# A change to a kernel

A Trainium2 kernel in raw Bass. Each change is traced through the code before it is run; then its result is given, and at the end why.

## The inputs

From the reference program:

~~~python
D_MODEL = 1024
BATCH = 1
SEQ = 512
DEPTH = 4
DEC_BATCH = 8
DEC_SEQ = 8
PAST_LEN = 1024
PAGE_SIZE = 128
N_MIXERS = 3
N_GMLP_LAYERS = (DEPTH + 2) // 3
N_CONV_LAYERS = (DEPTH + 1) // 3
N_MLA_LAYERS = DEPTH // 3
ALPHA = (2.0 * DEPTH) ** 0.25
BETA = (8.0 * DEPTH) ** -0.25
LN_EPS = 1e-5
RMS_EPS = 1e-6
GMLP_DIM = 2 * D_MODEL
GMLP_GROUPS = 8
GMLP_CHUNK = 128
CONV_WIDTH = 31
MLA_HEADS = 8
MLA_Q_RANK = 384
MLA_KV_RANK = 256
MLA_NOPE = 128
MLA_ROPE = 64
MLA_V = 128
ROPE_THETA = 10000.0
Q_BLOCK = 128
MLA_SCALE = (MLA_NOPE + MLA_ROPE) ** -0.5
FFN_DIM = ((8 * D_MODEL + 3 * 256 - 1) // (3 * 256)) * 256
kernel_name = 'hybrid_gmlp_conformer_mla_adaln_deepnorm_step'
~~~

The reference program's inputs, by name, type and shape:

~~~text
x_prompt: float32 [1, 512, 1024]
x_sample: float32 [8, 8, 1024]
cache_ckv: float32 [1, 80, 128, 256]
cache_krope: float32 [1, 80, 128, 64]
state_conv: float32 [1, 8, 30, 1024]
page_table: int32 [8, 8]
c_prompt: float32 [1, 1024]
c_sample: float32 [8, 1024]
ada_w: float32 [4, 1024, 6144]
ada_b: float32 [4, 6144]
ln_mix_g: float32 [4, 1024]
ln_mix_b: float32 [4, 1024]
ln_ffn_g: float32 [4, 1024]
ln_ffn_b: float32 [4, 1024]
ffn_w_gate: float32 [4, 1024, 2816]
ffn_w_up: float32 [4, 1024, 2816]
ffn_w_down: float32 [4, 2816, 1024]
gmlp_w_in: float32 [2, 1024, 4096]
gmlp_ln_g: float32 [2, 2048]
gmlp_ln_b: float32 [2, 2048]
gmlp_w_s: float32 [2, 8, 128, 128]
gmlp_b_s: float32 [2, 8, 128]
gmlp_w_out: float32 [2, 2048, 1024]
conv_w_pw1: float32 [1, 1024, 2048]
conv_b_pw1: float32 [1, 2048]
conv_w_dw: float32 [1, 31, 1024]
conv_b_dw: float32 [1, 1024]
conv_ln_g: float32 [1, 1024]
conv_ln_b: float32 [1, 1024]
conv_w_pw2: float32 [1, 1024, 1024]
conv_b_pw2: float32 [1, 1024]
mla_w_down: float32 [1, 1024, 704]
mla_g_q: float32 [1, 384]
mla_g_kv: float32 [1, 256]
mla_w_uq: float32 [1, 384, 1536]
mla_w_uk: float32 [1, 256, 8, 128]
mla_w_uv: float32 [1, 256, 8, 128]
mla_w_o: float32 [1, 1024, 1024]
~~~

## The kernel

This version passes the check below. Parts that the changes do not touch are left out, as marked.

~~~python
from contextlib import ExitStack, contextmanager
import numpy as np
import concourse.bass as bass
from concourse import mybir
F32 = mybir.dt.float32
F32R = mybir.dt.float32r
I32 = mybir.dt.int32
ACT = mybir.ActivationFunctionType
ALU = mybir.AluOpType
AX = mybir.AxisListType
P = 128
D = 1024
KT = D // P
SEQ = 512
DEC_B, DEC_T = 8, 8
NS = DEC_B * DEC_T
TOK = SEQ + NS
HALF = TOK // 2
HP = SEQ - HALF
TT = 5
DEPTH = 4
NC = 1 + DEC_B
ADA_M = 6 * KT
FFN = 2816
# ... lines 25 to 30 stand in the diff
DOWN = QR + KVR + ROPE
PAGES, PAGE = 8, 128
PAST = PAGES * PAGE
R = HEADS * DEC_T
ALPHA = (2.0 * DEPTH) ** 0.25
LN_EPS, RMS_EPS = 1e-5, 1e-6
SCALE = (NOPE + ROPE) ** -0.5
# ... lines 38 to 43 stand in the diff
class Tally:
    def __init__(self, start=0):
        self.v = start
        self.n = start
    def up(self, k=1):
        self.v = self.v + k
        self.n += k
        return self.v
@contextmanager
def rolled(eng, trips, *steps):
    starts = [(t, s, t.v, t.n) for t, s in steps]
    if trips == 1:
        yield 0
        for t, s, v, n in starts:
            assert t.n == n + s
        return
    with eng.Fori(0, trips) as i:
        for t, s, v, n in starts:
            t.v = i * s + v
        yield i
    for t, s, v, n in starts:
        assert t.n == n + s, (t.n, n, s)
        t.v, t.n = v + trips * s, n + trips * s
# ... lines 67 to 73 stand in the diff
    return slice(h * HALF, (h + 1) * HALF)
def trunk(nc, A, O):
    ctx = ExitStack()
    with ctx:
        def sem(name):
            return ctx.enter_context(nc.semaphore(name))
        top = [-(-nc.sbuf_base // 64) * 64]
        def at(name, shape, dt, offset):
            return nc.alloc_sbuf_tensor_at(name, shape, dt, offset=offset)
# ... lines 83 to 87 left out
        def sb(name, shape, dt=F32):
# ... lines 89 to 103 left out
        ident = sb("ident", [P, P])
        ones = sb("ones", [P, P])
        xa = sb("xa", [P, KT, TOK])
        par = sb("par", [P, C_END])
        cs = sb("cs", [P, 2 * DEPTH, KT, NC])
        cb = sb("cb", [P, 2 * DEPTH, KT, NC])
# ... lines 110 to 115 left out
        w_raw = sb("w_raw", [P, RAW, UNIT])
        w_hi = sb("w_hi", [P, SLOTS, UNIT], F32R)
        w_lo = sb("w_lo", [P, SLOTS, UNIT], F32R)
        HB = 2 * KT * TOK * 4
# ... lines 120 to 125 stand in the diff
        LNB = 4 * TOK * 8
        ln_at = region(LNB)
# ... lines 128 to 133 left out
        hf = lp("hf", [P, 2, HALF])
# ... lines 135 to 161 left out
        full = sp2("full", [P, 2, FULL])
        yc = sp2("yc", [P, KT, TOK])
        stT = sp2("stT", [P, KT, DEC_B * CTX])
        snew = sp2("snew", [P, 2, NS])
        wdT = sp2("wdT", [P, KT, CW])
        st_p = sp2("st_p", [CTX, D])
        st_s = sp2("st_s", [NS, D])
# ... lines 169 to 175 stand in the diff
        qrT = sp3("qrT", [P, HEADS // 2, TOK])
        uv = at("uv", [P, 2, D], F32, qr_at)
        qas = sp3("qas", [P, 2, DEC_B, HEADS, DEC_T])
        ml = Place(ln_at, LNB, "mla-ln")
        ckv = ml("ckv", [P, TT, KVR])
# ... lines 181 to 191 left out
        pg = ms("pg", [P, PAGES, KVR])
        pgr = ms("pgr", [P, PAGES, ROPE])
        pgT = ms("pgT", [P, 2, PAST])
        pgrT = ms("pgrT", [ROPE, PAST])
# ... lines 196 to 200 left out
        spT = mq("spT", [P, PAGES + 1, HEADS * DEC_T])
        scx = at("scx", [HEADS * DEC_T, KVR], F32, mq.at)
# ... lines 203 to 206 left out
        rtab = ma("rtab", [P, TT, ROPE])
        gqk = ma("gqk", [P, QR + KVR])
        ssq = ma("ssq", [P, TT, 2])
# ... lines 210 to 215 stand in the diff
        pb = ctx.enter_context(nc.psum_tensor("pb", [P, 8, 512], F32))
# ... lines 217 to 222 stand in the diff
        split_free = sem("split_free")
        acc_ready = sem("acc_ready")
        acc_free = sem("acc_free")
        aux_ready = sem("aux_ready")
        aux_free = sem("aux_free")
        coef_ready = sem("coef_ready")
        n_ready = sem("n_ready")
        hf_ready = sem("hf_ready")
        h_ready = sem("h_ready")
        xa_ready = sem("xa_ready")
        a_ready = sem("a_ready")
        sq_ready = sem("sq_ready")
# ... lines 235 to 243 left out
        gb_full = [sem(f"gb_full{i}") for i in range(2)]
        vn_ready = sem("vn_ready")
# ... lines 246 to 251 stand in the diff
        mla_in = sem("mla_in")
        kv_ready = sem("kv_ready")
# ... lines 254 to 259 left out
        p_ready = sem("p_ready")
        pt_ready = sem("pt_ready")
# ... lines 262 to 268 stand in the diff
        yo_ready = sem("yo_ready")
        y_out = [sem(f"y_out{i}") for i in range(2)]
        pool_passed, pe_passed, act_passed = [sem(n + "_passed") for n in ("pool", "pe", "act")]
        out_done = sem("out_done")
        def settle(eng, passed):
            eng.sem_inc(passed, 1)
        def one(t, m, cols=slice(None)):
            if isinstance(m, int):
                return t[:, m, cols]
            return t[:, bass.ds(m, 1), cols].rearrange("p a n -> p (a n)")
# ... lines 279 to 285 left out
        def one1(t, m, off):
            return t[:, off + m:off + m + 1] if isinstance(m, int) else t[:, bass.ds(m + off, 1)]
# ... lines 288 to 318 left out
        def _(sp):
# ... lines 320 to 335 left out
            for dst, src in loads:
                sp.dma_start(dst, src).then_inc(const_in, 16)
            units = Tally()
# ... lines 339 to 355 stand in the diff
                    per = [0, 0]
                    for u, srcs in enumerate(units_of(0)):
                        per[(units.n + u) % RAW] += 16 * len(srcs)
                    with rolled(sp, trips, (units, n), (arrived[0], per[0]), (arrived[1], per[1]), *steps) as i:
                        for u, srcs in enumerate(units_of(i)):
                            if before_unit:
                                before_unit(i, u)
                            sp.wait_ge(split_full, units.v + 1)
# ... lines 364 to 374 left out
            for l in range(DEPTH):
# ... lines 376 to 413 left out
                else:
                    segs = list(mla_units(j))
                    sp.wait_ge(h_ready, 16 * t + 9)
                    sp.dma_start(rtab[:], A["c_rope"]).then_inc(mla_in, 16)
                    sp.dma_start(gqk[:, 0:QR], A["mla_g_q"][j].partition_broadcast(P)).then_inc(mla_in, 16)
                    sp.dma_start(gqk[:, QR:], A["mla_g_kv"][j].partition_broadcast(P)).then_inc(mla_in, 16)
# ... lines 420 to 423 left out
                    stream(segs[0:3])
                    sp.wait_ge(pt_in, 16)
                    sp.wait_ge(sc_ready, 1)
# ... lines 427 to 441 stand in the diff
                    stream(segs[3:4])
                    a_n.up(16)
                stream(ffn_units(l))
                a_n.up(2 * FFN // P)
            for tt in range(TT):
                sp.wait_ge(yo_ready, tt + 1)
                dst = (O["y_prompt"][0, tt * P:(tt + 1) * P, :] if tt < 4
                       else O["y_sample"].rearrange("b t d -> (b t) d"))
                sp.dma_start(dst, yo[0:dst.shape[0], tt % 2, :]).then_inc(y_out[tt % 2], 16)
# ... lines 451 to 454 left out
                sp.wait_ge(vo_done[n], VOUTS * 16 + 16)
            sp.wait_ge(kv_out, 64)
# ... lines 457 to 466 stand in the diff
                    for u, srcs in enumerate(units_of(0)):
# ... lines 468 to 474 stand in the diff
                            pool.wait_ge(raw_full[r], arrived[r].v)
                            pool.wait_ge(split_free, units.v + 1)
                            settle(pool, pool_passed)
                            nc.gpsimd.tensor_scalar(w_hi[:, s, 0:w], w_raw[:, r, 0:w], 1.0, 1.0, ALU.mult, ALU.mult)
                            pool.drain()
                            nc.gpsimd.tensor_tensor(w_lo[:, s, 0:w], w_raw[:, r, 0:w],
# ... lines 481 to 490 stand in the diff
                slots = [(U.n + n) % SLOTS for n in range(k)]
                U.up(k)
                return slots
            def mm(out, lhsT, rhs, start, stop):
                return nc.tensor.matmul(out, lhsT, rhs, start=start, stop=stop)
            def flush(k):
                pe.drain().then_inc(split_free, k)
            def acc_bank():
                pe.wait_ge(acc_free, G.v + 1)
                return G.n % BANKS
            def aux_bank():
                pe.wait_ge(aux_free, X.v + 1)
                return BANKS + X.n % BANKS
            def product(out, ks, w_at, m_hi, m_lo, w_moves=False):
                n = len(ks)
                for q, k in enumerate(ks):
                    s, cols = w_at(k)
# ... lines 508 to 527 left out
            def transposes(parts):
                b = aux_bank()
                settle(pe, pe_passed)
                for n, (c0, src) in enumerate(parts):
                    rows, cols = src.shape
                    last = nc.tensor.transpose(pb[0:cols, b, c0:c0 + rows], src, ident[0:rows, 0:rows])
                last.then_inc(aux_ready, 1)
                X.up()
# ... lines 536 to 552 left out
            def gate_up(count, wait_h):
                with rolled(pe, count // 2, (U, 4), (G, 8)):
                    for m in range(2):
                        s_a, s_b = take_units(2)
                        for h in range(2):
                            for s in (s_a, s_b):
                                half_product(s, KT, h, (h_hi, h_lo), wait_h)
# ... lines 560 to 562 left out
            for n, rows in enumerate((P, DEPTH * ADA_M - P, P, C_END - C_PW1)):
                transposes([(0, stage[0:rows, n, :])])
            for tt in range(TT):
                rows = P if tt < 4 else NS
# ... lines 567 to 592 stand in the diff
                            last = nc.tensor.transpose(pb[:, b, i * NC:(i + 1) * NC], ada_row[:, c, i * P:(i + 1) * P],
                                                       ident[0:NC, 0:NC])
                        last.then_inc(aux_ready, 1)
                        X.up()
            def gmlp(l):
                t = 2 * l
                with rolled(pe, 2, (U, 8), (G, 20)):
                    for gg in range(4):
                        slots = take_units(2)
                        for tt in range(TT):
                            pe.wait_ge(h_ready, 16 * t + (8 if tt < 2 else 16))
# ... lines 604 to 639 left out
            def conv(l):
# ... lines 641 to 645 left out
                FR = Tally()
                with rolled(pe, 4, (U, 4), (G, 8), (X, 4), (FR, 2)):
                    for m in range(2):
                        s_a, s_b = take_units(2)
                        for h in range(2):
                            for s in (s_a, s_b):
# ... lines 652 to 660 stand in the diff
                stats()
            def tok_major(chunks, kts, hi, lo, waits):
                for slots_of, n, nslots in chunks:
                    slots = take_units(nslots)
                    for tt in range(TT):
                        if waits is not None:
                            pe.wait_ge(h_ready, waits + (8 if tt < 2 else 16))
# ... lines 668 to 674 left out
            def mla(l):
# ... lines 676 to 740 left out
                for n in range(NA):
# ... lines 742 to 744 left out
                    for kb in range(n // HEADS + 1):
                        last = nc.tensor.transpose(pb[:, 6 + n % 2, kb * P:(kb + 1) * P],
                                                   pexp[:, n % 2, kb * P:(kb + 1) * P], ident[:])
                    last.then_inc(pt_ready, 1)
                    if n + 2 < NA:
                        scores(n + 2)
# ... lines 751 to 764 stand in the diff
                        b = aux_bank()
                        o = pb[0:R, b, 0:k1 - k0]
                        for c in range(2):
                            mm(o, qas[:, c, b_].rearrange("p h t -> p (h t)"), kc[:, c, k0:k1], c == 0, False)
# ... lines 769 to 786 stand in the diff
                for h in range(HEADS):
                    for hf_ in range(2):
                        b = acc_bank()
                        for c in range(2):
                            last = mm(pb[:, b, 0:HALF], uv[:, c, h * P:(h + 1) * P], qaT[:, c, h, half_cols(hf_)],
                                      c == 0, c == 1)
                        last.then_inc(acc_ready, 1)
# ... lines 794 to 815 left out
        def _(act):
# ... lines 817 to 821 left out
            def apply(t):
                for h in range(2):
# ... lines 824 to 828 left out
                    def residual(m):
                        act.wait_ge(h_ready, n + m + 1)
                        fn(xa[:, m, half_cols(h)], xa[:, m, half_cols(h)], ACT.Identity,
                           scale=ag[:, t, m:m + 1], bias=ab[:, t, m:m + 1]).then_inc(xa_ready, 1)
                    w = HALF if h == 0 else HP
                    for m in range(KT):
# ... lines 835 to 842 stand in the diff
            def final():
                t = 2 * DEPTH
                for h in range(2):
# ... lines 846 to 848 left out
                    for m in range(KT):
                        act.wait_ge(n_ready, 16 * t + 8 * h + m + 1)
                        fn(xa[:, m, half_cols(h)], xa[:, m, half_cols(h)], ACT.Identity,
                           scale=ag[:, t, m:m + 1], bias=ab[:, t, m:m + 1]).then_inc(xa_ready, 1)
# ... lines 853 to 908 left out
            def conv(l):
                YC = Tally()
                def squares(i):
                    for m in range(2):
                        act.wait_ge(yc_ready, YC.up())
                        for h in range(2):
                            act.wait_ge(q_done, Q.v + 1)
                            settle(act, act_passed)
                            fn(sqt[:, h, :], one(yc, i * 2 + m, half_cols(h)), ACT.Square).then_inc(sq_ready, 1)
# ... lines 918 to 920 left out
                act.dma_start(O["new_conv_prompt"][0, 0], st_p[:]).then_inc(out_done, 16)
                act.dma_start(O["new_conv_sample"][0, :, CTX - DEC_T:, :], st_s[:]).then_inc(out_done, 16)
                for h in range(2):
                    act.wait_ge(var_ready, SV.up())
                    fn(rstd[:, half_cols(h)], rstd[:, half_cols(h)], ACT.Sqrt, bias=epsl[:, 0:1]
                       ).then_inc(std_ready, 1)
# ... lines 927 to 934 stand in the diff
                G.up(15)
                act.wait_ge(d_ready, 1)
# ... lines 937 to 941 left out
                for n, width in enumerate((QR, KVR)):
                    last = fn(ssq[:, :, n], ssq[:, :, n], ACT.Sqrt, scale=1.0 / width, bias=epsl[:, 1:2])
                last.then_inc(ssq_ready, 1)
# ... lines 945 to 963 left out
                for n in range(NA):
# ... lines 965 to 968 left out
                    if n >= 2:
                        act.wait_ge(acc_ready, G.v - 1)
# ... lines 971 to 973 left out
                for b in range(DEC_B):
                    act.wait_ge(nm_ready, NA + b + 1)
                    for q in range(3):
                        k0, k1 = (q * 512, (q + 1) * 512) if q < 2 else (PAST, PAST + P)
                        fn(sp_[:, k0:k1], pb[0:R, SAMPLE_BANK(b, q), 0:k1 - k0], ACT.Exp, scale=SCALE,
                           bias=satt[:, 0:1], accum_out=satt[:, 1 + q:2 + q])
                    act.drain().then_inc(se_ready, 1)
                G.up(2 * HEADS)
                KA.up(16)
                down(True)
            apply(0)
            for l in range(DEPTH):
# ... lines 986 to 996 left out
        def _(dve):
            v = nc.vector
            G, X, SG = Tally(), Tally(), Tally()
            ST, SQ, GB = Tally(), Tally(), [Tally(), Tally()]
            def aux():
                dve.wait_ge(aux_ready, X.v + 1)
                b = BANKS + X.n % BANKS
                X.up()
                return b
            def split(hi, lo, src):
                v.tensor_copy(hi, src)
                dve.drain()
                return v.tensor_tensor(lo, src, hi.bitcast(F32), ALU.subtract)
# ... lines 1010 to 1022 left out
            for tt in range(TT):
                n = P if tt < 4 else NS
                for q in range(2):
                    v.tensor_copy(xa[:, 4 * q:4 * q + 4, tt * P:tt * P + n],
                                  pb[:, aux(), :].rearrange("p (m t) -> p m t", m=4)[:, :, 0:n]
                                  ).then_inc(aux_free, 1)
            v.memset(ag[:, 0, :], ALPHA)
            v.memset(ab[:, 0, :], 0.0)
            def ln_rows(kind, l):
                c0 = C_LN + 32 * kind + KT * l
                return par[:, c0:c0 + KT]
            for l in range(DEPTH):
# ... lines 1035 to 1040 stand in the diff
                                        par[:, bass.ds(i * 8 + (c * 4 + ADA_M * l), 4)].unsqueeze(2)
                                        .to_broadcast([P, 4, NC]), ALU.add).then_inc(aux_free, 1)
                dve.drain()
                part = [mod[:, KT * n:KT * (n + 1), :] for n in range(6)]
                for n in range(2):
                    t = 2 * l + n
                    shift, scale, g = part[3 * n:3 * n + 3]
                    v.tensor_copy(gate[:, t], g)
                    if t:
                        gain, bias = [ln_rows(2 * (1 - n) + e, l - 1 + n).unsqueeze(2).to_broadcast([P, KT, NC])
# ... lines 1051 to 1081 left out
            def apply(t):
                for h in range(2):
# ... lines 1084 to 1086 left out
                    for m in range(KT):
                        if t and m + 1 < KT:
                            normalise(xa[:, m + 1, half_cols(h)], half_cols(h), n_ready)
                        if h:
# ... lines 1091 to 1093 left out
                            dve.drain()
                            v.tensor_tensor(o, bt(xa[:, m, SEQ:TOK]), sc, ALU.mult)
# ... lines 1096 to 1103 stand in the diff
                    statistics(h)
                    for m in range(KT):
# ... lines 1106 to 1110 left out
            def add_sums(y, h):
                v.tensor_tensor(s_sum[:, half_cols(h)], s_sum[:, half_cols(h)], y, ALU.add)
                dve.wait_ge(sq_ready, SQ.up())
                v.tensor_tensor(s_sq[:, half_cols(h)], s_sq[:, half_cols(h)], sqt[:, h, :], ALU.add
                                ).then_inc(q_done, 1)
# ... lines 1116 to 1156 left out
            def gmlp(l):
# ... lines 1158 to 1182 left out
                for ph in range(2):
                    with rolled(dve, 2, (G, 8), (X, 8), (SG, 8), (GB[0], 48), (GB[1], 48), (VO, 16)) as i:
                        for gg in range(2):
# ... lines 1186 to 1196 left out
                            for mt in range(2):
# ... lines 1198 to 1206 left out
                                for h in range(2):
# ... lines 1208 to 1216 left out
                                    split(one(a_hi, m, half_cols(h)), one(a_lo, m, half_cols(h)), u_sb[:, half_cols(h)]
                                          ).then_inc(a_ready, 1)
# ... lines 1219 to 1226 left out
            def conv(l):
                v.memset(full[:, :, 0:CTX], 0.0)
# ... lines 1229 to 1234 stand in the diff
                        m = i * 2 + mm_
                        fs = full_s(full[:, mm_, :])
                        v.tensor_copy(fs[:, :, 0:CTX], one(stT, m).rearrange("p (b r) -> p b r", b=DEC_B))
                        b1 = one1(par, m, C_PW1)
                        for h in range(2):
                            dve.wait_ge(acc_ready, G.v + 2)
# ... lines 1241 to 1246 left out
                            v.scalar_tensor_tensor(out=full[:, mm_, CTX + h * HALF:CTX + h * HALF + w],
                                                   in0=ps[:, 0:w], scalar=b1, in1=sg[:, h, 0:w],
                                                   op0=ALU.add, op1=ALU.mult).then_inc(acc_free, 2)
                            G.up(2)
                        dve.drain()
# ... lines 1252 to 1275 stand in the diff
                                .to_broadcast([P, KT, NC]), ALU.mult)
                dve.drain()
# ... lines 1278 to 1281 left out
                for h in range(2):
                    statistics(h)
                    cols = half_cols(h)
                    normalise(yc[:, 0, cols], cols, yc_ready)
                    for m in range(KT):
# ... lines 1287 to 1293 stand in the diff
                for c0, n in DCH:
                    for tt in range(TT):
                        dve.wait_ge(acc_ready, G.v + 1)
                        v.tensor_copy(dtok[:, tt, c0:c0 + n], pb[:, G.n % BANKS, 0:n]).then_inc(acc_free, 1)
                        G.up()
                dve.drain().then_inc(d_ready, 1)
                for q in range(4):
                    v.tensor_copy(ukT[:, 2 * q:2 * q + 2, :].rearrange("p h c -> p (h c)"), pb[:, aux(), :]
                                  ).then_inc(aux_free, 1)
# ... lines 1303 to 1409 left out
                def evac_context(n):
                    qb, h = divmod(n, HEADS)
                    dve.wait_ge(acc_ready, G.v + 1)
                    v.tensor_copy(qaT[:, :, h, qb * P:(qb + 1) * P],
                                  pb[:, G.n % BANKS, 0:2 * P].rearrange("p (c q) -> p c q", c=2)).then_inc(acc_free, 1)
                    G.up()
                maxima(0)
                for n in range(NA):
                    if n + 1 < NA:
                        maxima(n + 1)
                    scale_rows(n)
# ... lines 1421 to 1432 stand in the diff
                    v.tensor_tensor(m_, m_, smask[:, b, :], ALU.add)
                    dve.drain()
                    for q in range(3):
                        v.reduce_max(satt[:, 5 + q:6 + q], pb[0:R, banks[q], 0:512 if q < 2 else P], AX.X)
                    dve.drain()
# ... lines 1438 to 1458 stand in the diff
                        split(a_hi[:, h, half_cols(hf_)], a_lo[:, h, half_cols(hf_)], pb[:, G.n % BANKS, 0:HALF]
                              ).then_inc(acc_free, 1)
                        dve.drain().then_inc(a_ready, 1)
# ... lines 1462 to 1514 left out
def kernel(**inputs):
# ... lines 1516 to 1519 left out
    feeds, A, O = {}, {}, {}
    for name, a in arrays.items():
        feeds["in_" + name] = a
        A[name] = nc.dram_tensor("in_" + name, a.shape, mybir.dt.from_np(a.dtype), kind="ExternalInput").ap()
    for name, shape in OUTS_.items():
        O[name] = nc.dram_tensor("out_" + name, shape, F32, kind="ExternalOutput").ap()
# ... lines 1526 to 1528 left out
~~~

## The check

Each version is built for the chip and then run in the instruction-level simulator with its race detector on. The run must end, and the outputs must be finite and agree with the reference within bounds. A version can fail by a data race, a semaphore race, a deadlock, NaN or inf, wrong values, a read of memory that it has not written, or a refusal by the build. The simulator fills memory that was never written with NaN and refuses most reads of bytes that still belong to an earlier tile. The race detector takes semaphore waits and drains, with what follows from them, as order. Queue order serves between TensorE's matmuls and transposes, except in the row-tile case below; on another engine it does not order a compute instruction's write after an earlier compute instruction's read, whatever the distance. It also counts as data races, when nothing orders them, two engines on one PSUM bank and 32-partition quadrant, reads included; two matmuls from different row tiles of one tiling mode into one bank and quadrant; and two Pool instructions in which different Q7 cores both read or both write the same 16 partitions, the cores being counted from each operand's start partition. A wait on an engine's compute instruction covers its earlier compute instructions. Most reads of SBUF or PSUM bytes last written under another tensor's name are refused, padding included.

## Change 1, to the kernel above

~~~diff
--- before.py
+++ after.py
@@ -25,6 +25,7 @@
 GDIM = 2048
 GROUPS = 8
 CW = 31
+PE_TAPS = 10
 CTX = CW - 1
 HEADS, NOPE, ROPE, VD = 8, 128, 64, 128
 QR, KVR = 384, 256
@@ -38,6 +39,7 @@
 NEG = -1e30
 UNIT = 1024
 RAW, SLOTS, BANKS = 2, 4, 4
+ADA_RING = 8
 C_ADA, C_LN, C_PW1, C_DW, C_CG, C_CB, C_PW2, C_C = 0, 192, 320, 336, 344, 352, 360, 368
 C_END = C_C + NC * KT
 FULL = CTX + SEQ + DEC_B * (CTX + DEC_T)
@@ -67,7 +69,7 @@
 N_SETUP = 16
 OUTS, VOUTS = 3, 8
 def SAMPLE_BANK(b, q):
-    return BANKS + (13 * b + 6 + q) % BANKS
+    return BANKS + (7 * b - (b > 0) + q) % BANKS
 def token_tile(t):
     return slice(TOK - P, TOK) if t == TT - 1 else slice(t * P, (t + 1) * P)
 def half_cols(h):
@@ -120,6 +122,7 @@
         h_at = region(HB)
         h_hi = at("h_hi", [P, KT, TOK], F32R, h_at)
         h_lo = at("h_lo", [P, KT, TOK], F32R, h_at + HB // 2)
+        ada_sb = at("ada_sb", [P, ADA_RING, UNIT], F32, h_at)
         a_at = region(HB)
         a_hi = at("a_hi", [P, KT, TOK], F32R, a_at)
         a_lo = at("a_lo", [P, KT, TOK], F32R, a_at + HB // 2)
@@ -169,7 +172,10 @@
         gbw = sp2("gbw", [P, KT, NC])
         ca = Place(a_at, HB, "conv-act")
         wd_in = ca("wd_in", [CW, D])
+        prod_at = ca.at
         st_in = ca("st_in", [4 * CTX, 2, D])
+        prod = at("prod", [P, DEC_B, DEC_T, CW], F32, prod_at)
+        diag = ca("diag", [P, 2, PE_TAPS, P])
         sp3 = Place(s_at, SB, "mla")
         qaT = sp3("qaT", [P, 2, HEADS, TOK])
         qr_at = sp3.at
@@ -210,6 +216,9 @@
         mb = Place(a_at, HB, "mla-act2")
         cmask = mb("cmask", [P, P])
         smask = mb("smask", [HEADS * DEC_T, DEC_B, P])
+        pg_b = mb("pg_b", [P, PAGES, KVR])
+        pgr_b = mb("pgr_b", [P, PAGES, ROPE])
+        pgs, pgrs = (pg, pg_b), (pgr, pgr_b)
         att = mb("att", [P, 2, 8])
         satt = mb("satt", [R, 8])
         yo = at("yo", [P, 2, D], F32, s_at)
@@ -217,6 +226,7 @@
         const_in = sem("const_in")
         const_made = sem("const_made")
         raw_full = [sem(f"raw_full{i}") for i in range(RAW)]
+        ada_full = [sem(f"ada_full{i}") for i in range(ADA_RING)]
         ada_used = sem("ada_used")
         act_c = sem("act_c")
         split_full = sem("split_full")
@@ -246,6 +256,9 @@
         vo_done = [sem(f"vo_done{i}") for i in range(2)]
         st_in_full = sem("st_in_full")
         full_ready = sem("full_ready")
+        wd_ready = sem("wd_ready")
+        diag_free = sem("diag_free")
+        diag_ready = sem("diag_ready")
         st_ready = sem("st_ready")
         d_ready = sem("d_ready")
         ssq_ready = sem("ssq_ready")
@@ -262,7 +275,7 @@
         pt_copied = sem("pt_copied")
         mask_in = sem("mask_in")
         pt_in = sem("pt_in")
-        pg_full = sem("pg_full")
+        pg_full = [sem(f"pg_full{i}") for i in range(2)]
         pg_used = sem("pg_used")
         se_ready = sem("se_ready")
         uv_full = sem("uv_full")
@@ -339,17 +352,15 @@
             arrived = [Tally(), Tally()]
             ada_u = Tally()
             for l in range(DEPTH):
-                with rolled(sp, 6, (ada_u, 8), (arrived[0], 64), (arrived[1], 64)) as i:
+                with rolled(sp, 6, (ada_u, 8)) as i:
                     for c in range(2):
                         for q in range(4):
                             sp.wait_ge(ada_used, ada_u.v + 1)
-                            s = ada_u.n % RAW
-                            sp.dma_start(w_raw[:, s, :].rearrange("p (k n) -> p k n", k=2),
+                            s = ada_u.n % ADA_RING
+                            sp.dma_start(ada_sb[:, s, :].rearrange("p (k n) -> p k n", k=2),
                                          wcols(A["ada_w"][l], 2 * q, 2 * q + 2, i * 1024 + c * 512, 512)
-                                         ).then_inc(raw_full[s], 16)
-                            arrived[s].up(16)
+                                         ).then_inc(ada_full[s], 16)
                             ada_u.up()
-            sp.wait_ge(ada_used, ada_u.v + RAW)
             def stream(segments, before_unit=None, steps=()):
                 for trips, units_of in segments:
                     n = len(units_of(0))
@@ -427,15 +438,15 @@
                     sp.dma_start(cmask[:], A["c_causal"]).then_inc(mask_in, 16)
                     sp.dma_start(smask[:], A["c_smask"]).then_inc(mask_in, 16)
                     for b in range(DEC_B):
-                        if b:
-                            sp.wait_ge(pg_used, b)
+                        if b >= 2:
+                            sp.wait_ge(pg_used, b - 1)
                         for g in range(PAGES):
                             page = sp.value_load(pt_sb[0:1, b * PAGES + g:b * PAGES + g + 1],
                                                  min_val=0, max_val=A["cache_ckv"].shape[1] - 1)
-                            sp.dma_start(pg[:, g, :].unsqueeze(1), A["cache_ckv"][j, bass.ds(page, 1)]
-                                         .rearrange("a p c -> p a c")).then_inc(pg_full, 16)
-                            sp.dma_start(pgr[:, g, :].unsqueeze(1), A["cache_krope"][j, bass.ds(page, 1)]
-                                         .rearrange("a p c -> p a c")).then_inc(pg_full, 16)
+                            sp.dma_start(pgs[b % 2][:, g, :].unsqueeze(1), A["cache_ckv"][j, bass.ds(page, 1)]
+                                         .rearrange("a p c -> p a c")).then_inc(pg_full[b % 2], 16)
+                            sp.dma_start(pgrs[b % 2][:, g, :].unsqueeze(1), A["cache_krope"][j, bass.ds(page, 1)]
+                                         .rearrange("a p c -> p a c")).then_inc(pg_full[b % 2], 16)
                     sp.wait_ge(pg_used, DEC_B)
                     sp.dma_start(uv[:], A["mla_w_uv"][j].rearrange("(c p) h v -> p c (h v)", p=P)
                                  ).then_inc(uv_full, 16)
@@ -457,10 +468,11 @@
         @block.gpsimd
         def _(pool):
             pool.sem_inc(split_full, RAW)
+            DG = Tally()
             units = Tally()
-            arrived = [Tally(16 * DEPTH * 24), Tally(16 * DEPTH * 24)]
+            arrived = [Tally(), Tally()]
             for l in range(DEPTH):
-                segs = (gmlp_units, conv_units, mla_units)[l % 3](l // 3)
+                segs = list((gmlp_units, conv_units, mla_units)[l % 3](l // 3))
                 for trips, units_of in [*segs, *ffn_units(l)]:
                     n = len(units_of(0))
                     per = [0, 0]
@@ -468,7 +480,10 @@
                         per[(units.n + u) % RAW] += 16 * len(srcs)
                     words = [sum(s.shape[1] * s.shape[2] for s in srcs) for srcs in units_of(0)]
                     parts = [len(srcs) for srcs in units_of(0)]
-                    with rolled(pool, trips, (units, n), (arrived[0], per[0]), (arrived[1], per[1])):
+                    taps = l % 3 == 1 and units_of is segs[0][1]
+                    if taps:
+                        pool.wait_ge(wd_ready, 1)
+                    with rolled(pool, trips, (units, n), (arrived[0], per[0]), (arrived[1], per[1]), (DG, 2 * taps)) as i:
                         for w, k in zip(words, parts):
                             s, r = units.n % SLOTS, units.n % RAW
                             arrived[r].up(16 * k)
@@ -481,10 +496,18 @@
                                                     w_hi[:, s, 0:w].bitcast(F32), ALU.subtract
                                                     ).then_inc(split_full, 1)
                             units.up()
+                        for m in range(2 if taps else 0):
+                            pool.wait_ge(diag_free, DG.up())
+                            settle(pool, pool_passed)
+                            nc.gpsimd.tensor_tensor(
+                                diag[:, m], ident[:].unsqueeze(1).to_broadcast([P, PE_TAPS, P]),
+                                one(wdT, i * 2 + m, slice(0, PE_TAPS)).unsqueeze(2).to_broadcast([P, PE_TAPS, P]),
+                                ALU.mult).then_inc(diag_ready, 1)
         @block.tensor
         def _(pe):
-            pe.sem_inc(ada_used, RAW)
+            pe.sem_inc(ada_used, ADA_RING)
             pe.sem_inc(split_free, SLOTS)
+            pe.sem_inc(diag_free, 2)
             U, G, X, AR = Tally(), Tally(), Tally(), Tally()
             def take_units(k):
                 pe.wait_ge(split_full, U.v + k + RAW)
@@ -567,26 +590,28 @@
                 for q in range(2):
                     transposes([(i * P, x_in[0:rows, tt, (4 * q + i) * P:(4 * q + i + 1) * P]) for i in range(4)])
             pe.wait_ge(act_c, 1)
-            ada_u = Tally()
-            arrived = [Tally(), Tally()]
+            ada_u, ada_in = Tally(), Tally()
             for l in range(DEPTH):
-                with rolled(pe, 6, (ada_u, 8), (X, 4), (arrived[0], 64), (arrived[1], 64)):
+                with rolled(pe, 6, (ada_u, 8), (X, 4), (ada_in, 16)):
+                    ada_in.v = ada_in.v + 16
+                    ada_in.n += 16
+                    rows = X.v + BANKS
                     for c in range(2):
                         b = aux_bank()
                         for q in range(4):
-                            s = ada_u.n % RAW
-                            arrived[s].up(16)
-                            pe.wait_ge(raw_full[s], arrived[s].v)
+                            s = ada_u.n % ADA_RING
+                            pe.wait_ge(ada_full[s], ada_in.v)
                             for k in range(2):
                                 last = mm(pb[0:NC, b, :], cact[:, :, 2 * q + k],
-                                          w_raw[:, s, k * 512:(k + 1) * 512], q == 0 and k == 0, q == 3 and k == 1)
+                                          ada_sb[:, s, k * 512:(k + 1) * 512], q == 0 and k == 0, q == 3 and k == 1)
                             if q < 3:
                                 last.then_inc(ada_used, 1)
                             ada_u.up()
                         last.then_inc(aux_ready, 1)
                         pe.drain().then_inc(ada_used, 1)
                         X.up()
-                        pe.wait_ge(aux_free, X.v + BANKS)
+                    for c in range(2):
+                        pe.wait_ge(aux_free, rows + c + 1)
                         b = aux_bank()
                         settle(pe, pe_passed)
                         for i in range(4):
@@ -652,9 +677,15 @@
                                 half_product(s, KT, h, (h_hi, h_lo), 16 * t)
                         flush(2)
                     for m in range(2):
+                        pe.wait_ge(diag_ready, FR.v + 1)
                         pe.wait_ge(full_ready, FR.up())
-                        transposes([(0, full[:, m, SEQ:SEQ + CTX])])
-                        transposes([(0, snew[:, m, :])])
+                        b = aux_bank()
+                        for k in range(PE_TAPS):
+                            last = mm(pb[:, b, :], diag[:, m, k, :], full[:, m, k:k + SEQ], k == 0, k == PE_TAPS - 1)
+                        last.then_inc(aux_ready, 1)
+                        X.up()
+                        pe.drain().then_inc(diag_free, 1)
+                        transposes([(0, full[:, m, SEQ:SEQ + CTX]), (P, snew[:, m, :])])
                 stats()
                 AR.up(16)
                 down(KT)
@@ -751,14 +782,19 @@
                     contexts(n)
                 pe.wait_ge(sc_free, NA)
                 pe.wait_ge(pt_copied, NA)
+                def turn_pages(b_):
+                    pe.wait_ge(pg_full[b_ % 2], 16 * 16 * (b_ // 2 + 1))
+                    parts = [(pgs[b_ % 2], c * P, P, q) for c in range(2) for q in range(2)]
+                    for t_, c0, n, q in parts + [(pgrs[b_ % 2], 0, ROPE, q) for q in range(2)]:
+                        b = acc_bank()
+                        for i in range(4):
+                            last = nc.tensor.transpose(pb[0:n, b, i * P:(i + 1) * P], t_[:, 4 * q + i, c0:c0 + n],
+                                                       ident[:])
+                        last.then_inc(acc_ready, 1)
+                        G.up()
+                turn_pages(0)
                 for b_ in range(DEC_B):
-                    pe.wait_ge(pg_full, 16 * 16 * (b_ + 1))
-                    for c in range(2):
-                        for q in range(2):
-                            transposes([(i * P, pg[:, 4 * q + i, c * P:(c + 1) * P]) for i in range(4)])
-                    for q in range(2):
-                        transposes([(i * P, pgr[:, 4 * q + i, :]) for i in range(4)])
-                    pe.wait_ge(aux_free, X.v + BANKS)
+                    pe.wait_ge(acc_free, G.v + BANKS)
                     for q in range(3):
                         k0, k1 = (q * 512, (q + 1) * 512) if q < 2 else (TOK - P, TOK)
                         kc, kr_ = (pgT, pgrT) if q < 2 else (ckvT, krT)
@@ -769,18 +805,22 @@
                         mm(o, qrs[:, b_].rearrange("p h t -> p (h t)"), kr_[0:ROPE, k0:k1], False, True
                            ).then_inc(aux_ready, 1)
                         X.up()
-                    pe.wait_ge(aux_free, X.v + BANKS)
+                    if b_ + 1 < DEC_B:
+                        turn_pages(b_ + 1)
+                    if b_:
+                        transposes([(c * R, scx[:, c * P:(c + 1) * P]) for c in range(2)])
+                    pe.wait_ge(aux_free, X.v + BANKS - (1 if b_ else 0))
                     transposes([(g * R, sp_[:, g * P:(g + 1) * P]) for g in range(8)])
                     transposes([(0, sp_[:, PAST:])])
                     pe.wait_ge(aux_free, X.v + BANKS)
                     b = aux_bank()
                     for g in range(PAGES + 1):
-                        last = mm(pb[0:R, b, 0:KVR], spT[:, g, :], pg[:, g, :] if g < PAGES else ckv[:, 4, :],
+                        last = mm(pb[0:R, b, 0:KVR], spT[:, g, :], pgs[b_ % 2][:, g, :] if g < PAGES else ckv[:, 4, :],
                                   g == 0, g == PAGES)
                     last.then_inc(aux_ready, 1)
                     X.up()
-                    pe.wait_ge(aux_free, X.v + BANKS)
-                    transposes([(c * R, scx[:, c * P:(c + 1) * P]) for c in range(2)])
+                pe.wait_ge(aux_free, X.v + BANKS)
+                transposes([(c * R, scx[:, c * P:(c + 1) * P]) for c in range(2)])
                 pe.wait_ge(aux_free, X.v + BANKS)
                 pe.wait_ge(acc_free, G.v + BANKS)
                 pe.wait_ge(uv_full, 16)
@@ -835,8 +875,10 @@
                         act.wait_ge(n_ready, n + m + 1)
                         if n + m >= 2:
                             act.wait_ge(h_ready, n + m - 1)
-                        fn(hf[:, m % 2, 0:w], xa[:, m, h * HALF:h * HALF + w], ACT.Identity,
-                           scale=cs[:, t, m, 0:1], bias=cb[:, t, m, 0:1]).then_inc(hf_ready, 1)
+                        for dst in (hf[:, m % 2, 0:w], h_hi[:, m, h * HALF:h * HALF + w]):
+                            last = fn(dst, xa[:, m, h * HALF:h * HALF + w], ACT.Identity,
+                                      scale=cs[:, t, m, 0:1], bias=cb[:, t, m, 0:1])
+                        last.then_inc(hf_ready, 1)
                         if m:
                             residual(m - 1)
                     residual(KT - 1)
@@ -927,8 +969,10 @@
                     for m in range(KT):
                         act.wait_ge(yc_ready, KT + 8 * h + m + 1)
                         act.wait_ge(a_ready, KA.v + 8 - 1)
-                        fn(hf[:, m % 2, :], yc[:, m, half_cols(h)], ACT.Silu, scale=par[:, C_CG + m:C_CG + m + 1],
-                           bias=par[:, C_CB + m:C_CB + m + 1]).then_inc(hf_ready, 1)
+                        for dst in (hf[:, m % 2, :], a_hi[:, m, half_cols(h)]):
+                            last = fn(dst, yc[:, m, half_cols(h)], ACT.Silu, scale=par[:, C_CG + m:C_CG + m + 1],
+                                      bias=par[:, C_CB + m:C_CB + m + 1])
+                        last.then_inc(hf_ready, 1)
                         KA.up()
                 down(True)
             def mla(l):
@@ -1035,6 +1079,7 @@
                 with rolled(dve, 6, (X, 4)) as i:
                     for c in range(2):
                         v.tensor_copy(ada_row[:, c, :], pb[0:NC, aux(), :]).then_inc(aux_free, 1)
+                    for c in range(2):
                         b = aux()
                         v.tensor_tensor(mod[:, bass.ds(i * 8 + c * 4, 4), :],
                                         pb[:, b, 0:4 * NC].rearrange("p (m n) -> p m n", m=4),
@@ -1096,8 +1141,11 @@
                             dve.drain()
                             v.tensor_tensor(o, o, sh, ALU.add)
                             dve.drain()
+                            v.tensor_copy(h_hi[:, m, SEQ:TOK], hf[:, m % 2, HP:HALF])
+                            dve.drain()
                         dve.wait_ge(hf_ready, HF.up())
-                        split(h_hi[:, m, half_cols(h)], h_lo[:, m, half_cols(h)], hf[:, m % 2, :]).then_inc(h_ready, 1)
+                        v.tensor_tensor(h_lo[:, m, half_cols(h)], hf[:, m % 2, :],
+                                        h_hi[:, m, half_cols(h)].bitcast(F32), ALU.subtract).then_inc(h_ready, 1)
             HF = Tally()
             def final():
                 for h in range(2):
@@ -1229,6 +1277,7 @@
                 v.tensor_copy(wdT[:].rearrange("p k w -> p (k w)"), pb[:, aux(), 0:KT * CW]).then_inc(aux_free, 1)
                 for m in range(KT):
                     v.tensor_copy(stT[:, m, :], pb[:, aux(), 0:DEC_B * CTX]).then_inc(aux_free, 1)
+                dve.drain().then_inc(wd_ready, 1)
                 clear_sums()
                 with rolled(dve, 4, (G, 8), (X, 4), (SG, 4), (SQ, 4)) as i:
                     for mm_ in range(2):
@@ -1252,24 +1301,31 @@
                         v.tensor_copy(fs[:, :, CTX:], bt(snew[:, mm_, :]))
                         dve.drain().then_inc(full_ready, 1)
                         yp, ys = one(yc, m, slice(0, SEQ)), bt(one(yc, m, slice(SEQ, TOK)))
-                        for k in range(CW):
-                            w1 = one(wdT, m, slice(k, k + 1))
-                            xp, xs = full[:, mm_, k:k + SEQ], fs[:, :, k:k + DEC_T]
-                            if k == 0:
-                                bd = one1(par, m, C_DW)
-                                v.tensor_scalar(yp, xp, w1, bd, ALU.mult, ALU.add)
-                                v.tensor_scalar(ys, xs, w1, bd, ALU.mult, ALU.add)
-                            else:
-                                v.scalar_tensor_tensor(out=yp, in0=xp, scalar=w1, in1=yp, op0=ALU.mult, op1=ALU.add)
-                                v.scalar_tensor_tensor(out=ys, in0=xs, scalar=w1, in1=ys, op0=ALU.mult, op1=ALU.add)
+                        bd = one1(par, m, C_DW)
+                        win = fs[:, :, 0:DEC_T]
+                        win = bass.AP(tensor=win.tensor, offset=win.offset, ap=[*win.ap, [1, CW]])
+                        v.tensor_tensor(prod[:], win, one(wdT, m).unsqueeze(1).unsqueeze(1)
+                                        .to_broadcast([P, DEC_B, DEC_T, CW]), ALU.mult)
+                        v.tensor_scalar(yp, full[:, mm_, PE_TAPS:PE_TAPS + SEQ],
+                                        one(wdT, m, slice(PE_TAPS, PE_TAPS + 1)), bd, ALU.mult, ALU.add)
+                        dve.drain()
+                        v.reduce_sum(ys, prod[:], AX.X)
+                        for k in range(PE_TAPS + 1, CW):
+                            v.scalar_tensor_tensor(out=yp, in0=full[:, mm_, k:k + SEQ],
+                                                   scalar=one(wdT, m, slice(k, k + 1)), in1=yp,
+                                                   op0=ALU.mult, op1=ALU.add)
                             dve.drain()
+                        v.tensor_tensor(yp, yp, pb[:, aux(), :], ALU.add).then_inc(aux_free, 1)
+                        v.tensor_scalar(ys, ys, bd, None, ALU.add)
                         dve.drain().then_inc(yc_ready, 1)
+                        b = aux()
+                        for dst, n, c0 in ((st_p, CTX, 0), (st_s, NS, P)):
+                            last_ = v.tensor_copy(dst[:, bass.ds(m * P, P)], pb[0:n, b, c0:c0 + P])
+                        last_.then_inc(aux_free, 1)
+                    for mm_ in range(2):
                         for h in range(2):
-                            add_sums(one(yc, m, half_cols(h)), h)
-                    for mm_ in range(2):
-                        m = i * 2 + mm_
-                        for dst, n in ((st_p, CTX), (st_s, NS)):
-                            v.tensor_copy(dst[:, bass.ds(m * P, P)], pb[0:n, aux(), 0:P]).then_inc(aux_free, 1)
+                            add_sums(one(yc, i * 2 + mm_, half_cols(h)), h)
+                        dve.drain()
                 dve.drain().then_inc(st_ready, 1)
                 dve.wait_ge(xa_ready, 16 * (2 * l + 1))
                 v.tensor_tensor(gbw[:], gate[:, 2 * l], par[:, C_PW2:C_PW2 + KT].unsqueeze(2)
@@ -1287,7 +1343,8 @@
                         if m + 1 < KT:
                             normalise(yc[:, m + 1, cols], cols, yc_ready)
                         dve.wait_ge(hf_ready, HF.up())
-                        split(a_hi[:, m, cols], a_lo[:, m, cols], hf[:, m % 2, :]).then_inc(a_ready, 1)
+                        v.tensor_tensor(a_lo[:, m, cols], hf[:, m % 2, :], a_hi[:, m, cols].bitcast(F32), ALU.subtract
+                                        ).then_inc(a_ready, 1)
                 down(2 * l, True)
             def mla(l):
                 half = ROPE // 2
@@ -1421,12 +1478,20 @@
                     if n:
                         evac_context(n - 1)
                 evac_context(NA - 1)
+                def evac_pages():
+                    for dst in [pgT[:, c, q * 512:(q + 1) * 512] for c in range(2) for q in range(2)] + [
+                            pgrT[:, q * 512:(q + 1) * 512] for q in range(2)]:
+                        dve.wait_ge(acc_ready, G.v + 1)
+                        v.tensor_copy(dst, pb[0:dst.shape[0], G.n % BANKS, :]).then_inc(acc_free, 1)
+                        G.up()
+                def evac_sample_context(b):
+                    bk = aux()
+                    for c in range(2):
+                        last_ = v.tensor_copy(qaT[:, c, :, SEQ + DEC_T * b:SEQ + DEC_T * (b + 1)],
+                                              pb[:, bk, c * R:(c + 1) * R].rearrange("p (h t) -> p h t", h=HEADS))
+                    last_.then_inc(aux_free, 1)
+                evac_pages()
                 for b in range(DEC_B):
-                    for c in range(2):
-                        for q in range(2):
-                            v.tensor_copy(pgT[:, c, q * 512:(q + 1) * 512], pb[:, aux(), :]).then_inc(aux_free, 1)
-                    for q in range(2):
-                        v.tensor_copy(pgrT[:, q * 512:(q + 1) * 512], pb[0:ROPE, aux(), :]).then_inc(aux_free, 1)
                     banks = [aux() for _ in range(3)]
                     assert banks == [SAMPLE_BANK(b, q) for q in range(3)]
                     m_ = pb[0:R, banks[2], 0:P]
@@ -1438,21 +1503,21 @@
                     v.reduce_max(satt[:, 4:5], satt[:, 5:8], AX.X)
                     dve.drain()
                     v.tensor_scalar(satt[:, 0:1], satt[:, 4:5], -SCALE, None, ALU.mult).then_inc(nm_ready, 1)
+                    if b + 1 < DEC_B:
+                        evac_pages()
                     dve.wait_ge(se_ready, b + 1)
                     v.reduce_sum(satt[:, 4:5], satt[:, 1:4], AX.X)
                     dve.drain()
                     v.reciprocal(satt[:, 4:5], satt[:, 4:5])
                     dve.drain()
                     v.tensor_scalar(sp_[:], sp_[:], satt[:, 4:5], None, ALU.mult).then_inc(aux_free, 3)
+                    if b:
+                        evac_sample_context(b - 1)
                     v.tensor_copy(spT[:, 0:8, :].rearrange("p g r -> p (g r)"), pb[:, aux(), :]).then_inc(aux_free, 1)
                     v.tensor_copy(spT[:, 8, :], pb[:, aux(), 0:R]).then_inc(aux_free, 1)
                     v.tensor_copy(scx[:], pb[0:R, aux(), 0:KVR]).then_inc(aux_free, 1)
                     dve.drain().then_inc(pg_used, 1)
-                    bk = aux()
-                    for c in range(2):
-                        last_ = v.tensor_copy(qaT[:, c, :, SEQ + DEC_T * b:SEQ + DEC_T * (b + 1)],
-                                              pb[:, bk, c * R:(c + 1) * R].rearrange("p (h t) -> p h t", h=HEADS))
-                    last_.then_inc(aux_free, 1)
+                evac_sample_context(DEC_B - 1)
                 for h in range(HEADS):
                     for hf_ in range(2):
                         dve.wait_ge(acc_ready, G.v + 1)
~~~

### Trace

1. Hunks in order.
- Constants `PE_TAPS`, `ADA_RING`; new `SAMPLE_BANK`.
- `ada_sb` over the h region; `prod` over `st_in`; `diag` in "conv-act"; `pg_b`, `pgr_b` in "mla-act2".
- Semaphores `ada_full[8]`, `wd_ready`, `diag_free`, `diag_ready`, `pg_full[2]`.
- SP: ada weights go to `ada_sb`; pages are double-buffered.
- Pool: `diag` products per conv trip, tally `DG`.
- PE: ada order; ten taps as matmuls; merged state transposes; `turn_pages` on accumulator banks (tally G); delayed `scx` transposes.
- ACT: writes `h_hi` and `a_hi` itself.
- DVE: matching ada, conv, split, `evac_pages` and `evac_sample_context` changes.

2. Sizes. `ada_sb` is 8·1024·4 = 32768 bytes against HB = 2·8·576·4 = 36864. In "conv-act", `wd_in` takes 4096, `st_in` 8192 and `diag` 2·10·128·4 = 10240: 22528 in all. `prod` is 8·8·31·4 = 7936, within `st_in`. "mla-act2" adds 8192 + 2048 to about 4.7 KB. All fit.

3. Ada ring. PE gives `ada_used` 8 at the start, so SP units 0 to 7 pass and unit 8 waits for 9, the first release. Each trip fills each slot once, and `ada_in` gives 16, 32, ..., matching `ada_full[s]`. X runs rows c0, c1, then transposes c0, c1; DVE has the same order after its split loop. `rows + c + 1` with `rows = X.v + BANKS` at trip start means row c has been copied. Pool's `arrived` now starts at 0 because ada no longer touches `raw_full`. Consistent.

4. Does ACT's early `h_hi` write hit a live read? It waits `n_ready`, which DVE raises after the statistics or, at t = 0, presumably after the ada work whose `aux_ready` DVE waited on; those exact lines are left out. The sample columns are copied by DVE from `hf[:, m % 2, HP:HALF]` and drained before the subtraction. `hf_ready` sits on the second ACT write and covers the first.

5. Conv, Pool against PE. `diag_free` starts at 2. Trip 0 waits for 1 and 2; trip 1 for 3 and 4, which are PE's drains after the taps of trip 0; trip 3 for 7 and 8. PE waits `diag_ready` at `FR.v + 1`, so 1, 2, ... 8. Pool splits its four units before making the diagonals, and PE consumes those units before its taps, so no cycle arises there. The a region under `diag` is free once `wd_ready` follows PE's transposes, which queue after the previous FFN. `wdT` is written and drained before `wd_ready`. The conv segment's trip count is left out; PE's `rolled(pe, 4, (U, 4), ...)` agrees with four trips.

6. Conv, DVE. The window's last index is 7 + 30 = 37 < 38, inside one sample. `prod` covers `st_in` only after all `stT` copies waited on the transposes. Aux uses per trip: taps m0, transposes m0, taps m1, transposes m1, four on both engines. Two transposes share one bank at columns 0 to 127 and 128 to 255, in disjoint columns. `full[:, 0]` is rewritten in the next trip only after DVE has waited for both transposes. Tap matmul and DVE taps cover k = 0..9 and 10..30. Is the WAR on `prod` ordered? The drains of the tap loop lie between.

7. `a_hi` written by ACT covers `prod` and part of `diag`. `yc_ready` beyond KT follows DVE's waits on the tap banks, so PE has finished with `diag`. Closed.

8. Pages. b = 0 and 1 load at once; b = 2 waits `pg_used` ≥ 1, b = 7 waits 6. `pg_used` follows the context product of b − 2, the last reader. Each `pg_full` parity counts 256 per page set, and its next fill starts after that use.

9. Sample aux banks. b = 0 uses 3 + 2 + 1 = 6; later b use 3 + 1 + 2 + 1 = 7. So b starts at 7b − 1 for b > 0, as `SAMPLE_BANK` says. The `scx` transposes of b − 1 take the use four after the context's, so `aux_bank` already waits for the `scx` copy. The wait `X.v + BANKS - 1` leaves out only that transpose; the three score banks are freed by the scaling of `sp_`. Closed.

10. `turn_pages`. Six transposes for each of 8 samples: 48 uses of the accumulator banks that were formerly aux uses. PE does `G.up()` per transpose and DVE's `evac_pages` does `G.up()` six times, so these two agree. With four banks, PE's fifth transpose waits for DVE, which reaches `evac_pages` after the maxima without needing PE. No cycle. `pgT` is overwritten after `acc_ready` from a transpose queued behind the scores that read it.

11. Who else counts G? ACT keeps its own. In its mla it does `G.up(15)` (three column chunks by TT = 5) and `act.wait_ge(acc_ready, G.v - 1)`, and after the sample loop:
`G.up(2 * HEADS)`
`KA.up(16)`
`down(True)`
The 16 are PE's eight heads times two halves. The old page transposes used X, which ACT did not need to count here. The new ones raise `acc_ready` 48 times, and no ACT hunk adds 48.

12. Follow the lag. Let g be the true G after the uv products. PE and DVE hold g; ACT holds g − 48. ACT's next accumulator wait, for a use j past that point, asks for g − 48 + j + 1. `acc_ready` has already reached g when the uv products are done, so the first 48 such waits are met with no new product. Since 48 % 4 = 0, ACT still picks the right bank, and no assertion in `rolled` sees the lag because it compares each tally only with its own start.

13. Does ACT read banks after this? Its later bodies are left out, but the skipped count `G.up(2 * HEADS)` serves only a later use, and layer 2's FFN and layer 3's gmlp still follow. An ACT read of a bank for a gate or nonlinearity then no longer waits for the matmul that fills it. Other waits in those bodies (for a free SBUF slot, say) concern the consumer, not PE's completion. The Trainium skill's PSUM page says two engines on one bank and quadrant at once collide and are not arbitrated; the detector counts an unordered pair as a race.

14. Could it hang instead? ACT's waits are too low, never too high, so nothing blocks. Stale values would follow, but the unordered read of PSUM against PE's write comes first.

15. The remaining changes close on the printed lines. The fault is ACT's accumulator tally, 48 short after the mla sample loop, on every schedule. Forecast: a data race between ACT's PSUM read and PE's write after the mla samples.

Verdict before the run: it fails with a data race (chance of passing: 9 in 100).

### Result

The version failed with a data race.

~~~text
RaceCondition: Single-core race (core 0)
WRITE(xa_51) without proper synchronization with prior op READ(xa_51) which is Activation instruction #655, but this WRITE is only synchronized with Activation instructions through #654.
Prior Instruction I-21216 : ACT Activation out=[dt.float32@sqt_73_set:[[576, 128], [1, 288]]] in=[dt.float32@xa_51_set:R[Activation_tmp_21214][[4608, 128], [1, 288]], 0, 1, 0] func=ActivationFunctionType.Square  update:S[sq_ready]++1
Current Instruction I-28973 : DVE TensorScalarPtr out=[dt.float32@xa_51_set:R[DVE_tmp_28971][[4608, 128], [1, 288]]] in=[dt.float32@pb_set+512:[[4096, 128], [1, 288]], dt.float32@gate_57_set:R[DVE_tmp_28980][[576, 128], [1, 1]], dt.float32@xa_51_set:R[DVE_tmp_28971][[4608, 128], [1, 288]]] op0=AluOpType.mult reverse0=False op1=AluOpType.add reverse1=False apply_transpose=False is_tensor_scalar_addr=False is_scalar_tensor_tensor=True is_tensor_tensor_scan=False negate_second_output=False  update:S[acc_free]++1
~~~

## Trying a fix

Steps 11 and 12 found this: `G.up(2 * HEADS)` leaves ACT 48 short. The message shows it on `xa_51`, not PSUM. DVE's write raises `acc_free`, on which ACT's Square #655 likely waits by that tally; it read early, and DVE is ordered only after #654.

~~~diff
--- before.py
+++ after.py
@@ -1023,5 +1023,5 @@
                            bias=satt[:, 0:1], accum_out=satt[:, 1 + q:2 + q])
                     act.drain().then_inc(se_ready, 1)
-                G.up(2 * HEADS)
+                G.up(6 * DEC_B + 2 * HEADS)
                 KA.up(16)
                 down(True)
~~~

Six page transposes for each of 8 samples make 48, so ACT enters `down(True)` with the tally of PE and DVE, and its waits rise to the counts that those engines produce. 48 is a multiple of `BANKS`, so no bank choice moves, and nothing in ACT's sample loop reads `G`. No space is added. The remaining risk is a second fault in the layers after the samples, or in the values, which the run had not reached. Chance of passing: 84 in 100.

The patched version passed the check.

The run confirms that ACT's missing 48 was the fault, and on the simulated schedule no second one shows behind it; the patched version was not run on a chip. The patch cures the fault: it corrects a count, and gives up no overlap and no part of the change. That `Square` waits on `acc_free` by ACT's tally was the try's guess at left-out lines, marked likely; the pass fits it but does not show the wait.

## Why change 1 failed

The rule is the code's: by an engine's next wait on a semaphore, its tally must have counted every earlier use of that semaphore, whoever makes that use. Before the change the pages were turned on auxiliary banks, tally X, so `G.up(2 * HEADS)` was exact in ACT. A chip would be harmed too: the Trainium skill's architecture page says that engines synchronise only through semaphores, so squares of an `xa` without its update would give wrong statistics.

The trace in hindsight. Steps 11 and 12 decided it, and their count holds: 6 × 8 = 48 uses that ACT leaves out. The forecast of a data race was right, the pair was wrong.

Step 14, "the unordered read of PSUM against PE's write comes first", and step 15's forecast of "a data race between ACT's PSUM read and PE's write" are false for this run: the reported pair is ACT's `Square` reading `xa` in SBUF and DVE's residual write of `xa`. Step 13's "no longer waits for the matmul that fills it" concerns later reads, which this result does not decide.

Step 13 also looked on to "layer 2's FFN and layer 3's gmlp", though the printed `down(True)` comes directly after the short count. That step, and step 12's assumption that ACT waits on `acc_ready`, rested on left-out bodies.

The runs settle the doubt whether ACT's short count matters later. The patched version changes nothing but that count and passes, so no second fault showed in the check.

To carry over. When a change moves transfers from one shared bank ring and semaphore to another, recount the tally of every engine that waits on the new ring, including an engine that takes no part in the moved transfers, and test its next wait after them.
